# A change to a kernel

A Trainium2 kernel in Tile. Each change is traced through the code before it is run; then its result is given, and at the end why.

## The inputs

From the reference program:

~~~python
D_MODEL = 2048
BATCH = 1
SEQ = 256
DEPTH = 2
PLE_DIM = 256
MIX_WIDTH = D_MODEL
DN_WIDTH = MIX_WIDTH // 2
HG_WIDTH = MIX_WIDTH - DN_WIDTH
DN_HEAD_DIM = 128
DN_HEADS = DN_WIDTH // DN_HEAD_DIM
HG_HEAD_DIM = 128
HG_HEADS = HG_WIDTH // HG_HEAD_DIM
CONV_WIDTH = 4
DN_CHUNK = 64
HG_CHUNK = 64
NORM_EPS = 1e-6
L2_EPS = 1e-6
SPLITS = (3 * DN_WIDTH, DN_WIDTH, DN_HEADS, DN_HEADS, HG_WIDTH, HG_WIDTH, HG_WIDTH, HG_WIDTH)
IN_WIDTH = sum(SPLITS)
kernel_name = "hybrid_gdn_hgrn2_parallel_heads"
_drawn_inputs = setup_inputs
def setup_inputs(seed: int = 0) -> dict:
    key = jax.random.key(seed)
    ks = jax.random.split(key, 16)
    f32 = jnp.float32
    x = jax.random.normal(ks[0], (BATCH, SEQ, D_MODEL), f32)
    p = jax.random.normal(ks[1], (DEPTH, BATCH, SEQ, PLE_DIM), f32)
    norm_w = 1.0 + 0.02 * jax.random.normal(ks[2], (DEPTH, D_MODEL), f32)
    w_in = jax.random.normal(ks[3], (DEPTH, D_MODEL, IN_WIDTH), f32) * D_MODEL ** -0.5
    dn_conv_w = jax.random.normal(ks[4], (DEPTH, CONV_WIDTH, 3 * DN_WIDTH), f32) * CONV_WIDTH ** -0.5
    dn_A_log = jnp.log(jax.random.uniform(ks[5], (DEPTH, DN_HEADS), f32, 1.0, 16.0))
    dt = jnp.exp(jax.random.uniform(ks[6], (DEPTH, DN_HEADS), f32, np.log(1e-3), np.log(1e-1)))
    dn_dt_bias = dt + jnp.log(-jnp.expm1(-dt))
    dn_norm_w = 1.0 + 0.02 * jax.random.normal(ks[7], (DEPTH, DN_HEAD_DIM), f32)
    hg_lb_logits = 0.5 * jax.random.normal(ks[8], (DEPTH, HG_WIDTH), f32)
    hg_norm_w = 1.0 + 0.02 * jax.random.normal(ks[9], (DEPTH, HG_HEAD_DIM), f32)
    w_out = jax.random.normal(ks[10], (DEPTH, MIX_WIDTH, D_MODEL), f32) * MIX_WIDTH ** -0.5
    w_ple_up = jax.random.normal(ks[11], (DEPTH, PLE_DIM, D_MODEL), f32) * PLE_DIM ** -0.5
    w_ple_gate = jax.random.normal(ks[12], (DEPTH, D_MODEL, D_MODEL), f32) * D_MODEL ** -0.5
    final_norm_w = 1.0 + 0.02 * jax.random.normal(ks[13], (D_MODEL,), f32)
    return {"x": x, "p": p, "norm_w": norm_w, "w_in": w_in, "dn_conv_w": dn_conv_w,
            "dn_A_log": dn_A_log, "dn_dt_bias": dn_dt_bias, "dn_norm_w": dn_norm_w,
            "hg_lb_logits": hg_lb_logits, "hg_norm_w": hg_norm_w, "w_out": w_out,
            "w_ple_up": w_ple_up, "w_ple_gate": w_ple_gate, "final_norm_w": final_norm_w}
def setup_inputs(seed=0):
    import zlib
    import numpy as np
    out = dict(_drawn_inputs(seed))
    spreads = {}
    factors = {'norm_w': 2.826,
     'dn_norm_w': 6.296,
     'hg_lb_logits': 3.452,
     'hg_norm_w': 6.043,
     'final_norm_w': 2.774}
    for name, (base, spread) in spreads.items():
        noise = np.random.default_rng([zlib.crc32(name.encode()), seed]).standard_normal(out[name].shape)
        drawn = base * np.exp(spread * noise) if base else spread * noise
        out[name] = __import__('jax').numpy.asarray(drawn.astype(out[name].dtype))
    for name, factor in factors.items():
        out[name] = (out[name] * factor).astype(out[name].dtype)
    return out
~~~

## The kernel

This version passes the check below. Parts that the changes do not touch are left out, as marked.

~~~python
from contextlib import ExitStack
import numpy as np
import concourse.bass as bass
import concourse.tile as tile
from concourse import mybir
from concourse._compat import with_exitstack
F32 = mybir.dt.float32
F32R = mybir.dt.float32r
I32 = mybir.dt.int32
AF = mybir.ActivationFunctionType
ALU = mybir.AluOpType
PSUM = bass.MemoryType.PSUM
DEPTH, D, T, KT = 2, 2048, 256, 16
NG = 4
PIECES = ((0, 1), (1, 2), (2, 4))
NWARM = 8
RUNS = slice(0, 256), slice(256, 512)
BIG = float(2.0 ** 60)
EPS = 1e-6
START = {"dq": 0, "dk": 1024, "dv": 2048, "dz": 3072, "ba": 4096, "hq": 4112, "hf": 5136, "hi": 6160, "hz": 7184}
def chunk_cols(chunk):
    return [(START[k], 16) if k == "ba" else (START[k] + 256 * g, 256) for k, g in chunk]
DELAY = {
# ... lines 24 to 27 left out
DELAY_AT = {
# ... lines 29 to 38 left out
def delay(kind, g, step):
    return DELAY_AT.get(f"{kind}{g}{step}", DELAY[kind][step])
def in_order():
    kq = lambda g: (("dk", g), ("dq", g))
    vz = lambda g: (("dv", g), ("dz", g))
    fq = lambda g: (("hf", g), ("hq", g))
    iz = lambda g: (("hi", g), ("hz", g))
    return [(("dz", 0), ("ba", 0)), kq(0), (("dv", 0),), fq(0), kq(1), vz(1), iz(0), fq(1), kq(2), vz(2), iz(1),
            kq(3), vz(3), fq(2), iz(2), fq(3), iz(3)]
OUT_KTS = (0, 1, 2, 3, 4, 5, 8, 9, 10, 11, 6, 7, 12, 13, 14, 15)
def stage_plan(what, l):
    chunks = in_order() if what == "in" else [(("out", c),) for c in range(4)] if what == "out" else \
        [(("gate", c),) for c in range(4)]
    kts = OUT_KTS if what == "out" else tuple(range(KT))
    order = [(c, kts[q:q + 4]) for q in range(0, KT, 4) for c in (0, 1)]
    order += [(c, kts[q:q + 4]) for c in range(2, len(chunks)) for q in range(0, KT, 4)]
    return chunks, order
def make_plan():
    steps, off = [], 0
    def add(what, l, c, cols, k, first, last):
        nonlocal off
        n = sum(w for _, w in cols)
        steps.append(dict(what=what, l=l, c=c, cols=cols, n=n, kts=k, off=off, first=first, last=last))
        off += 128 * n * len(k)
# ... lines 63 to 90 left out
PAR = {}
def _lay_params():
    off = 0
    for name, n in (("nw", DEPTH * KT), ("dnw", DEPTH), ("hnw", DEPTH), ("cw", DEPTH * 24 * 4),
                    ("alog", DEPTH * 16), ("dtb", DEPTH * 16), ("lbl", DEPTH * 8)):
        PAR[name] = (off, n)
        off += n
    return off
NPAR = _lay_params()
UNITS = (1, 2, 4, 8, 16, 32)
NMASK = 32 + 32 * len(UNITS)
# ... lines 102 to 118 left out
def trunk(ctx: ExitStack, tc: tile.TileContext, head, xT, x, pT, W, par, fw, cst, msk, eye, out):
    nc = tc.nc
    pool = lambda name, bufs, **kw: ctx.enter_context(tc.tile_pool(name=name, bufs=bufs, **kw))
    cp = pool("const", 1)
    hp = pool("hres", 1)
    ap_ = pool("acts", 13)
    wr = pool("wraw", 3)
    ws = pool("wsplit", 3)
    tp = pool("tmp", 6)
    mp = pool("mix", 1)
    sp = pool("small", 2)
    pd = pool("psd", 3, space=PSUM)
    pm = pool("psm", 5, space=PSUM)
    V, S, G = nc.vector, nc.scalar, nc.gpsimd
    WRAW = 3
    h = [hp.tile([128, 2, 512], F32, name=f"h{c}") for c in range(4)]
    pr = cp.tile([128, NPAR], F32, name="pr")
    cs = cp.tile([128, 832], F32, name="cs")
    ms = cp.tile([128, NMASK], I32, name="ms")
    def first(out, in_):
        tc.keep_in_program_order(nc.sync.dma_start(out=out, in_=in_))
    NNW = KT
    xt = [mp.tile([128, 1024 if k else 1024 + NNW], F32, tag="et" if k < 2 else "kq", name=f"xt{k}", bufs=2)
          for k in range(4)]
    def xk(k, n=1):
        o = (0 if k // 4 else NNW) + T * (k % 4)
        return xt[k // 4][:, o:o + T * n]
    def xT_(i, j):
        return xT[128 * T * i:128 * T * j].rearrange("(p f) -> p f", p=128)
    def x_(k):
        first(xt[k], xT_(4 * k, 4 * k + 4))
    def xtok(c):
        first(h[c], x[c])
    follow = {
        2: lambda: x_(1),
        4: lambda: x_(2),
        5: lambda: first(pr, par),
        7: lambda: x_(3),
        9: lambda: first(cs, cst),
        17: lambda: first(ms, msk),
        22: lambda: xtok(0),
        25: lambda: xtok(1),
        28: lambda: xtok(2),
        31: lambda: xtok(3),
    }
    def first_loads():
        s = steps[0]
        n = s["n"]
        raw = raws[0] = wr.tile([128, 1088], F32, tag="raw", name="raw0")
        first(xt[0][:, :NNW + T], head)
        for i, j in PIECES:
            tc.keep_in_program_order(nc.scalar.dma_start(
                out=raw[:, n * i:n * j], in_=W[128 * n * i:128 * n * j].rearrange("(p f) -> p f", p=128)))
            if i:
                first(xt[0][:, NNW + T * i:NNW + T * j], xT_(i, j))
        S.preload_act_table_set("natural_log_exp_and_others")
        V.memset(zeros.bitcast(F32), 0.0)
        warm(NWARM // 2)
        begun = warm(NWARM // 2)
        load(1, after=begun)
        load(2)
        state["loaded"] = 3
    zeros = cp.tile([128, 128], F32R, name="zeros")
    warm_ps = pm.tile([128, 512], F32, tag="m", name="warm")
    def warm(n):
        return [PE.matmul(warm_ps, zeros, zeros.unsqueeze(1).to_broadcast([128, 4, 128]), start=True, stop=True)
                for _ in range(n)][0]
    def first_prep():
        n = steps[0]["n"]
        raw = raws.pop(0)
        w = [ws.tile([128, 1088], F32R, tag=t, name=t + "0") for t in ("whi", "wlo")]
        a = [[ap_.tile([128, 2 * T], F32R, tag=t, name=f"n0{t}{kp}") for t in ("ahi", "alo")] for kp in range(2)]
        for k in range(4):
            kp, sl, x, sc = k // 2, slice(T * (k % 2), T * (k % 2) + T), xk(k), xt[0][:, k:k + 1]
            wsl = slice(n * k, n * k + n)
            S.activation(a[kp][0][:, sl], x, AF.Copy, scale=sc)
            S.activation(w[0][:, wsl], raw[:, wsl], AF.Copy)
            V.scalar_tensor_tensor(a[kp][1][:, sl], x, sc, a[kp][0][:, sl].bitcast(F32), ALU.mult, ALU.subtract)
            V.tensor_tensor(w[1][:, wsl], raw[:, wsl], w[0][:, wsl].bitcast(F32), ALU.subtract)
        ready[0] = [(w[0][:, n * k:n * k + n], w[1][:, n * k:n * k + n]) for k in range(4)]
        state["prepped"] = 1
        return [tuple(t) for t in a]
    ident, ones, SL, UI = (cs[:, 128 * j:128 * j + 128] for j in range(4))
    keep, ident64 = cs[:, 512:768], cs[:, 768:832]
    epsc = cp.tile([128, 1], F32, name="epsc")
    G.memset(epsc, EPS)
    lnhd = cp.tile([128, 1], F32, name="lnhd")
    G.memset(lnhd, float(-0.5 * np.log(128.0)))
    onec = cp.tile([128, 1], F32, name="onec")
    G.memset(onec, 1.0)
    dr = pool("scratch", 1, space=bass.MemoryType.DRAM)
    d2 = dr.tile([66048], F32, name="d2")
    dfull = lambda d: d.rearrange("(i x) -> i x", i=4)[:, 0:16384].rearrange("i (p c) -> p i c", c=128)
    ddiag = lambda d: d.rearrange("(q x) -> q x", q=32)[:, 0:2048].rearrange("q (s f) -> q s f", s=16)[:, :, 0:16]
    SLr = cp.tile([128, 128], F32R, name="SLr")
    hA = cp.tile([128, 4, 128], F32, name="hA")
    def clear_scratch():
        V.tensor_copy(SLr, SL)
        G.memset(hA[64:128, :, 0:64], 0.0)
        zero = tp.tile([128, 512], F32, tag="tmp", name="zero")
        G.memset(zero, 0.0)
        tc.keep_in_program_order(nc.scalar.dma_start(out=dfull(d2), in_=zero.rearrange("p (i c) -> p i c", i=4)))
    def P(name, i, n=1):
        o = PAR[name][0] + i
        return pr[:, o:o + n]
    def bc(ap, n):
        return ap.unsqueeze(2).to_broadcast([ap.shape[0], ap.shape[1], n])
    def bc1(ap, n):
        return ap.unsqueeze(1).to_broadcast([ap.shape[0], n, ap.shape[1]])
    negA = cp.tile([128, DEPTH * 16], F32, name="negA")
    lb = cp.tile([128, DEPTH, 8], F32, name="lb")
    oml = cp.tile([128, DEPTH, 8], F32, name="oml")
    def gate_constants():
        S.activation(negA, P("alog", 0, DEPTH * 16), AF.Exp)
        V.tensor_scalar(negA, negA, -1.0, None, ALU.mult)
        lg = [P("lbl", 8 * l, 8) for l in range(DEPTH)]
        mx = sp.tile([128, 8], F32, tag="lb0", name="mx")
        V.tensor_tensor(mx, lg[0], lg[1], ALU.max)
        ee = sp.tile([128, DEPTH, 8], F32, tag="lb1", name="ee")
        for l in range(DEPTH):
            V.tensor_tensor(ee[:, l], lg[l], mx, ALU.subtract)
        S.activation(ee, ee, AF.Exp)
        den = sp.tile([128, 8], F32, tag="lb2", name="den")
        V.tensor_tensor(den, ee[:, 0], ee[:, 1], ALU.add)
        V.reciprocal(den, den)
        for l in range(DEPTH):
            V.tensor_tensor(ee[:, l], ee[:, l], den, ALU.mult)
        V.tensor_tensor(lb[:, 0], ee[:, 0], ee[:, 0], ALU.subtract)
        V.tensor_tensor(lb[:, 1], ee[:, 0], ee[:, 1], ALU.add)
        V.tensor_tensor(lb[:, 1], lb[:, 1], ee[:, 0], ALU.subtract)
        V.tensor_scalar(oml, lb, -1.0, 1.0, ALU.mult, ALU.add)
    class PEOrder:
        def matmul(self, *a, **k):
            return tc.keep_in_program_order(nc.tensor.matmul(*a, **k))
        def transpose(self, *a, **k):
            return tc.keep_in_program_order(nc.tensor.transpose(*a, **k))
    PE = PEOrder()
    live = []
    def spawn(gen):
        live.append([gen, 0])
        advance(live[-1])
    def advance(job):
        try:
            while True:
                r = next(job[0])
                if not callable(r) or not r():
                    job[1] = r
                    return
        except StopIteration:
            live.remove(job)
    def tick():
        for job in list(live):
            if callable(job[1]):
                if job[1]():
                    advance(job)
            else:
                job[1] -= 1
                if job[1] <= 0:
                    advance(job)
    steps, _ = make_plan()
    raws, ready = {}, {}
    LOOK, LOAD = 2, 4
    state = dict(next=0, loaded=0, prepped=0)
    def load(n, after=None):
        s = steps[n]
        f = s["n"] * len(s["kts"])
        raw = raws[n] = wr.tile([128, 1088], F32, tag="raw", name=f"raw{n}")
        i = nc.sync.dma_start(out=raw[:, :f], in_=W[s["off"]:s["off"] + 128 * f].rearrange("(p f) -> p f", p=128))
        if n <= 17:
            tc.keep_in_program_order(i)
        if after is not None:
            tc.add_manual_dep(i.ins, after.ins.name, mybir.DependencyInfo(
                mybir.DependencyClass.Sync, mybir.DependencyReason.DATA), reason="later")
        if n in follow:
            follow[n]()
    def prep(n):
        s = steps[n]
        f = s["n"] * len(s["kts"])
        raw = raws.pop(n)
        if n >= len(steps) - 2:
            ready[n] = [split(raw[:, 512 * j:512 * j + 512], j, None, f"w{n}") for j in range(2)]
            return
        hi = ws.tile([128, 1088], F32R, tag="whi", name=f"whi{n}")
        lo = ws.tile([128, 1088], F32R, tag="wlo", name=f"wlo{n}")
        w = f // 4 if n < 2 else f
        parts = [slice(j, j + w) for j in range(0, f, w)]
        for sl in parts:
            S.activation(hi[:, sl], raw[:, sl], AF.Copy)
        for sl in parts:
            V.tensor_tensor(lo[:, sl], raw[:, sl], hi[:, sl].bitcast(F32), ALU.subtract)
        ready[n] = [(hi[:, j * s["n"]:(j + 1) * s["n"]], lo[:, j * s["n"]:(j + 1) * s["n"]]) for j in range(len(s["kts"]))]
    def ahead(n):
        while state["loaded"] < min(len(steps), n + 1 + LOAD) or state["prepped"] < min(len(steps), n + 1 + LOOK):
            if state["loaded"] < min(len(steps), n + 1 + LOAD, state["prepped"] + WRAW):
                load(state["loaded"])
                state["loaded"] += 1
            else:
                prep(state["prepped"])
                state["prepped"] += 1
    def products(n, m, psums, act, js=range(4), run=None, parts=range(3)):
# ... lines 319 to 326 left out
        for j, (hi, lo) in enumerate(ready[n]):
# ... lines 328 to 332 left out
            for i, (a, b) in enumerate(((ah, hi), (ah, lo), (al, hi))):
                if i not in parts:
                    continue
                PE.matmul(o, a, b[:, cols], start=(s["first"] and j == 0 and i == 0),
                          stop=(s["last"] and j == len(ready[n]) - 1 and i == 2))
    def run_step(psums, act):
# ... lines 339 to 356 left out
    def tmp(name, shape=(128, 512)):
        return tp.tile([128, 512], F32, tag="tmp", name=name)
    def sigmoid(dst, src, e=None):
        if e is None:
            S.activation(dst, src, AF.Exp, scale=-1.0)
            V.tensor_scalar(dst, dst, BIG, 1.0, ALU.min, ALU.add)
        else:
            S.activation(e, src, AF.Exp, scale=-1.0)
            V.tensor_scalar(e, e, BIG, None, ALU.min)
            V.tensor_scalar(dst, e, 1.0, None, ALU.add)
        S.activation(dst, dst, AF.Ln)
        S.activation(dst, dst, AF.Exp, scale=-1.0)
    def ev(name):
        return mp.tile([128, 512], F32, tag="ev", name=name, bufs=1)
    def small(tag, n=4):
        return sp.tile([128, n], F32, tag=tag, name=tag)
    def split(src, kp, scales, name):
        hi = ap_.tile([128, 2 * T], F32R, tag="ahi", name=f"{name}hi{kp}")
        lo = ap_.tile([128, 2 * T], F32R, tag="alo", name=f"{name}lo{kp}")
        if scales is None:
            S.activation(hi, src, AF.Copy)
            V.tensor_tensor(lo, src, hi.bitcast(F32), ALU.subtract)
            return hi, lo
        w = 2 * T // len(scales)
        for j, sc in enumerate(scales):
            S.activation(hi[:, w * j:w * j + w], src[:, w * j:w * j + w], AF.Copy, scale=sc)
        for j, sc in enumerate(scales):
            sl = slice(w * j, w * j + w)
            V.scalar_tensor_tensor(lo[:, sl], src[:, sl], sc, hi[:, sl].bitcast(F32), ALU.mult, ALU.subtract)
        return hi, lo
    def norm_scales(l, kp):
        return [P("nw", l * KT + 2 * kp + j) for j in range(2)]
    def turn(c, name, scales):
        out = []
        for half in range(2):
            ps = pm.tile([128, 512], F32, tag="m", name=f"{name}t{c}{half}")
            for j in range(2):
                for m in range(2):
                    k = 2 * half + j
                    PE.transpose(ps[:, 256 * j + 128 * m:256 * j + 128 * m + 128], h[c][:, m, 128 * k:128 * k + 128], ident)
            out.append(split(ps, 2 * c + half, scales(2 * c + half), name))
        return out
    first_ss = []
    def first_squares(kp):
        sq = mp.tile([128, 512], F32, tag="R", name=f"x2{kp}", bufs=2) if not kp else tmp(f"x2{kp}")
        S.activation(sq, xk(2 * kp, 2), AF.Square)
        if kp:
            V.tensor_tensor(first_ss[0], first_ss[0], sq, ALU.add)
        else:
            first_ss.append(sq)
    def first_rt():
        ps = pm.tile([128, 512], F32, tag="m", name="x2s")
        for m in range(2):
            for j in range(2):
                PE.matmul(ps[:, m:m + 1], first_ss[0][:, 256 * j + 128 * m:256 * j + 128 * m + 128], onec,
                          start=j == 0, stop=j == 1)
        return rms_token(ps[:, 0:2], slice(0, 2), "s0")
    def rms_token(ss, ms, name):
        small2 = lambda x: mp.tile([128, 2], F32, tag=x, name=name + x, bufs=2)[:, ms]
        r, x, t = small2("rt"), small2("rtx"), small2("rtt")
        V.tensor_scalar(x, ss, 1.0 / D, EPS, ALU.mult, ALU.add)
        return rsqrt_newton(r, x, t)
    def rsqrt_newton(r, x, t):
        S.activation(r, x, AF.Ln)
        S.activation(r, r, AF.Exp, scale=-0.5)
        V.tensor_tensor(t, r, r, ALU.mult)
        V.scalar_tensor_tensor(t, t, -0.5, x, ALU.mult, ALU.mult)
        V.scalar_tensor_tensor(r, t, 1.5, r, ALU.add, ALU.mult)
        return r
    class Stat:
        def __init__(self, name):
            self.name = name
            self.ss = mp.tile([128, 2, 4], F32, tag="ss", name=name + "ss", bufs=2)
        def add(self, c, m):
            S.activation(tmp(self.name + f"sq{c}{m}"), h[c][:, m], AF.Square,
                         accum_out=self.ss[:, m, c:c + 1])
        def cols(self):
            x = mp.tile([128, 2], F32, tag="ssum", name=self.name + "sum", bufs=2)
            V.tensor_reduce(x.unsqueeze(2), self.ss, mybir.AxisListType.X, ALU.add)
            return rms_token(x, slice(0, 2), self.name)
    def mix(tag, n, bufs, name):
        return mp.tile([128, n], F32, tag=tag, name=name, bufs=bufs)
    def v4(ap):
        return ap.rearrange("p (a b) -> p a b", b=128)
    def head_norm(o, f, sz, nw, kp, y, name, wait):
        yt = tmp(name + "yt")
        for i in range(4):
            hh, t = divmod(i, 2)
            V.scalar_tensor_tensor(v4(yt)[:, i], o[:, i], f[:, i:i + 1],
                                   sz[:, 256 * t + 128 * hh:256 * t + 128 * hh + 128], ALU.mult, ALU.mult)
        yield wait
        ps = pm.tile([128, 512], F32, tag="m", name=name + "yp")
        for i in range(4):
            PE.transpose(ps[:, 128 * i:128 * i + 128], v4(yt)[:, i], ident)
        y[kp] = split(ps, kp, [nw], name)
    def gate_z(ps, c0, rt, name):
        zs = ev(name + "zs")
        for t in range(2):
            S.activation(zs[:, 256 * t:256 * t + 256], ps[t][:, c0:c0 + 256], AF.Copy, scale=rt[:, t:t + 1])
        sz = mix("sz", 512, 3, name + "sz")
        sigmoid(sz, zs)
        G.tensor_tensor(sz, zs, sz, ALU.mult)
        return sz
    def evict(ps, c0, n, rt, name):
        et = mix("et", 1024, 2, name + "et")[:, :2 * n].rearrange("p (t n) -> p t n", t=2)
        for t in range(2):
            S.activation(et[:, t], ps[t][:, c0:c0 + n], AF.Copy, scale=rt[:, t:t + 1])
        return et
    def turned(et, c0, name):
        ps = pm.tile([128, 512], F32, tag="m", name=name)
        for i in range(4):
            hh, t = divmod(i, 2)
            PE.transpose(ps[:, 128 * i:128 * i + 128], et[:, t, c0 + 128 * hh:c0 + 128 * hh + 128], ident)
        return ps
    def rms_factor(f, ss):
        S.activation(f, ss, AF.Ln, scale=1.0 / 128, bias=epsc)
        S.activation(f, f, AF.Exp, scale=-0.5)
    class DN:
        def __init__(self, l, g, row, y):
            self.l, self.g, self.row, self.y = l, g, row, y
            self.n, self.done = f"dn{l}{g}", set()
        def after(self, x):
            return lambda: x in self.done
        def wait(self, step):
            return delay("d", self.g, step)
        def dz(self, ps, c0):
            self.sz = gate_z(ps, c0, self.row.rt, self.n)
            self.done.add("z")
            yield 1
        def decay(self):
            g, n = self.g, self.n
            self.beta = self.row.beta[:, 4 * g:4 * g + 4]
            gg = self.row.gg[:, 4 * g:4 * g + 4]
            ugs = []
            for j in range(2):
                ug = tp.tile([128, 512], F32R, tag="tmp", name=n + f"ug{j}")
                G.tensor_tensor(v4(ug), bc1(UI, 4), bc(self.row.gp[j][:, 4 * g:4 * g + 4].bitcast(F32), 128), ALU.mult)
                ugs.append(ug)
            yield self.wait("D")
            pD = pm.tile([128, 512], F32, tag="m", name=n + "pD")
            for j in range(2):
                PE.matmul(pD, SLr, ugs[j], start=j == 0, stop=j == 1)
            self.Dt = mix("Dt", 512, 1, n + "Dt")
            S.activation(self.Dt, pD, AF.Exp)
            pG = pm.tile([128, 512], F32, tag="m", name=n + "pG")
            PE.matmul(pG[:, :2], UI, gg[:, 1::2], start=True, stop=True)
            self.eG, self.neG = small("eG", 2), small("neG", 2)
            S.activation(self.eG, pG[:, :2], AF.Exp)
            V.tensor_scalar(self.neG, self.eG, -1.0, None, ALU.mult)
            self.done.add("D")
        def conv(self, ps, which):
            l, g, n = self.l, self.g, self.n + "qkv"[which]
            ac = tmp(n + "ac")
            w0 = lambda m: (l * 24 + which * 8 + 2 * g + m) * 4
            for m in range(2):
                sl = slice(256 * m, 256 * m + 256)
                S.activation(ac[:, sl], ps[:, sl], AF.Copy, scale=P("cw", w0(m) + 3))
            for m in range(2):
                for j in (2, 1, 0):
                    a = ac[:, 256 * m + 3 - j:256 * m + 256]
                    V.scalar_tensor_tensor(a, ps[:, 256 * m:256 * m + 253 + j], P("cw", w0(m) + j), a, ALU.mult, ALU.add)
            sg = tmp(n + "sg")
            sigmoid(sg, ac)
            return ac, sg
        def conv_silu_kq(self, ps, which, w):
            ac, sg = self.conv(ps, which)
            for hh in range(2):
                V.tensor_tensor(self.kq[:, hh, :, w, :], v4(ac[:, 256 * hh:256 * hh + 256]),
                                v4(sg[:, 256 * hh:256 * hh + 256]), ALU.mult)
        def stat(self, w, name):
            ps = pm.tile([128, 512], F32, tag="m", name=self.n + name)
            for i in range(4):
                PE.transpose(ps[:, 128 * i:128 * i + 128], self.kq[:, i // 2, i % 2, w, :], ident)
            ss = small(name)
            for i in range(4):
                S.activation(sp.tile([128, 128], F32, tag="junk", name="junk", bufs=1), ps[:, 128 * i:128 * i + 128],
                             AF.Square, accum_out=ss[:, i:i + 1])
            return ps, ss
        def dkdq(self, ps, c0):
            n = self.n
            et = evict(ps, c0, 512, self.row.rt, n + "kq")
            yield self.wait("c")
            pk, pq = turned(et, 0, n + "pkc"), turned(et, 256, n + "pqc")
            self.kq = mix("kq", 1024, 2, n + "kq").rearrange("p (h t w c) -> p h t w c", h=2, t=2, w=2)
            self.conv_silu_kq(pk, 1, 0)
            spawn(self.k_side())
            self.conv_silu_kq(pq, 0, 1)
            spawn(self.q_side())
        def k_side(self):
# ... lines 546 to 548 left out
            pk, ss = self.stat(0, "ssk")
            self.ktail = mix("ktail", 256, 1, n + "kt")
            V.tensor_tensor(v4(self.ktail), v4(pk)[:, 0::2], v4(self.Dt)[:, 0::2, 127:128].to_broadcast([128, 2, 128]),
                            ALU.mult)
# ... lines 553 to 562 left out
        def q_side(self):
            n, kq = self.n, self.kq
            yield self.wait("q")
            yield self.after("k")
            Bt = self.Bt = v4(mix("Bt", 512, 1, n + "Bt"))
            self.QK = v4(mix("QK", 512, 2, n + "QK"))
            Dt = v4(self.Dt)
            for hh in range(2):
                pg = pm.tile([128, 512], F32, tag="m", name=n + f"pg{hh}")
                for t in range(2):
                    PE.matmul(pg[:, 256 * t:256 * t + 256], kq[:, hh, t, 0, :],
                              kq[:, hh, t, :, :].rearrange("p w c -> p (w c)"), start=True, stop=True)
                for t in range(2):
# ... lines 576 to 580 left out
            d1 = dr.tile([66048], F32, tag="dB", name=n + "d1", bufs=2)
            nc.scalar.dma_start(out=dfull(d1), in_=Bt)
            fx = tmp(n + "fx")[0:32].rearrange("q (w a b) -> q w a b", w=2, a=16)
            F, X = fx[:, 0], fx[:, 1]
            nc.scalar.dma_start(out=X, in_=eye)
# ... lines 586 to 595 left out
            for c in range(1, 16):
                pr_ = sp.tile([32, 15, 15], F32, tag="prod", name=n + f"pr{c}", bufs=1)
                i = V.tensor_tensor(pr_[:, :c, :c], X[:, :c, :c], bc1(F[:, :c, c], c), ALU.mult)
                if c == 1:
                    tc.keep_in_program_order(i)
                V.tensor_reduce(X[:, :c, c:c + 1], pr_[:, :c, :c], mybir.AxisListType.X, ALU.add)
            nc.scalar.dma_start(out=ddiag(d2), in_=X)
            Tt = self.Tt = v4(mix("Tt", 512, 1, n + "Tt"))
            nc.scalar.dma_start(out=Tt, in_=dfull(d2))
            yield self.wait("T")
            Tn = tmp(n + "T16")
            tc.keep_in_program_order(V.transpose(Tn, Tt.rearrange("p a b -> p (a b)")))
            yield self.wait("t16")
            pp = pm.tile([128, 512], F32, tag="m", name=n + "pp16")
            two = lambda ap: ap.rearrange("p (b c) -> p b c", b=2)
            for i in range(4):
                for b in (0, 64):
                    PE.matmul(pp[b:b + 64, 32 * i:32 * i + 32], Bt[b:b + 64, i, b:b + 64],
                              two(v4(Tn)[b:b + 64, i, b:b + 64])[:, :, 0:16], start=True, stop=True)
            Pp = tmp(n + "P16")
            S.copy(Pp[:, :256].rearrange("p (a w b) -> p a w b", w=2, b=16),
                   pp[:, :128].rearrange("p (a b) -> p a b", b=16).unsqueeze(2).to_broadcast([128, 8, 2, 16]))
            yield self.wait("p16")
            px = pm.tile([128, 512], F32, tag="m", name=n + "px16")
            for i in range(4):
                for b in (0, 64):
                    PE.matmul(px[b:b + 64, 32 * i:32 * i + 32], Pp[b:b + 64, 64 * i:64 * i + 64],
                              two(Tt[b:b + 64, i, b:b + 64])[:, :, 16:32], start=True, stop=True)
            for b in (0, 64):
                V.copy_predicated(Tt[b:b + 64, :, b:b + 64].rearrange("p i (b c) -> p i b c", b=2)[:, :, :, 16:32],
                                  bc1(ms[b:b + 64, 0:32], 4).rearrange("p i (b c) -> p i b c", b=2),
                                  px[b:b + 64, :128].rearrange("p (i b c) -> p i b c", i=4, b=2))
            Tn = tmp(n + "T32")
            for b in (0, 64):
                V.transpose(v4(Tn)[b:b + 32, :, 0:32], Tt[b:b + 32, :, b:b + 32])
            yield self.wait("t32")
            pp = pm.tile([128, 512], F32, tag="m", name=n + "pp32")
            for i in range(4):
                for b in (0, 64):
                    PE.matmul(pp[b + 32:b + 64, 32 * i:32 * i + 32], Bt[b:b + 32, i, b + 32:b + 64],
                              v4(Tn)[b:b + 32, i, 0:32], start=True, stop=True)
            Pp = tmp(n + "P32")
            for b in (0, 64):
                S.copy(Pp[b + 32:b + 64, :128], pp[b + 32:b + 64, :128])
            yield self.wait("p32")
            px = pm.tile([128, 512], F32, tag="m", name=n + "px32")
            for i in range(4):
                for b in (0, 64):
                    PE.matmul(px[b:b + 32, 32 * i:32 * i + 32], Pp[b + 32:b + 64, 32 * i:32 * i + 32],
                              Tt[b + 32:b + 64, i, b + 32:b + 64], start=True, stop=True)
            for b in (0, 64):
                S.copy(Tt[b:b + 32, :, b + 32:b + 64], px[b:b + 32, :128].rearrange("p (a b) -> p a b", b=32))
            Tn = tmp(n + "T64")
            V.transpose(Tn[0:64], Tt[0:64].rearrange("p a b -> p (a b)"))
            V.memset(v4(Tn)[0:32, :, 32:64], 0.0)
# ... lines 651 to 653 left out
            pp = pm.tile([128, 512], F32, tag="m", name=n + "pp64")
            for i in range(4):
                PE.matmul(pp[64:128, 64 * i:64 * i + 64], Bt[0:64, i, 64:128], v4(Tn)[0:64, i, 0:64],
                          start=True, stop=True)
            Pp = tmp(n + "P64")
            S.copy(Pp[64:128, :256], pp[64:128, :256])
            yield self.wait("p64")
            px = pm.tile([128, 512], F32, tag="m", name=n + "px64")
            for i in range(4):
                PE.matmul(px[0:64, 64 * i:64 * i + 64], Pp[64:128, 64 * i:64 * i + 64], Tt[64:128, i, 64:128],
                          start=True, stop=True)
            S.copy(Tt[0:64, :, 64:128], px[0:64, :256].rearrange("p (a b) -> p a b", b=64))
            self.done.add("T")
        def dv(self, ps, c0):
            n, kq, g = self.n, self.kq, self.g
            et = evict(ps, c0, 256, self.row.rt, n + "v")
            yield self.wait("c")
            ac, sg = self.conv(turned(et, 0, n + "pvc"), 2)
            V.tensor_tensor(ac, ac, sg, ALU.mult)
            yield self.wait("v")
            yield self.after("k")
            pv = pm.tile([128, 512], F32, tag="m", name=n + "pv")
            for i in range(4):
                PE.transpose(pv[:, 128 * i:128 * i + 128], ac[:, 128 * i:128 * i + 128], ident)
            R = v4(mix("R", 512, 2, n + "R"))
            V.tensor_tensor(R, v4(pv), bc(self.invn, 128), ALU.mult)
            yield self.after("T")
            yield self.wait("z0")
            v1 = v4(mix("v1", 512, 1, n + "v1"))
            pz = pm.tile([128, 512], F32, tag="m", name=n + "pz0")
            for hh in range(2):
                PE.matmul(pz[:, 128 * hh:128 * hh + 128], self.Tt[:, 2 * hh], R[:, 2 * hh], start=True, stop=True)
            V.tensor_tensor(v1[:, 0::2], v4(pz)[:, 0:2], bc(self.b[:, 0::2], 128), ALU.mult)
            yield self.wait("S")
            pS = pm.tile([128, 512], F32, tag="m", name=n + "pS")
            for hh in range(2):
                PE.matmul(pS[:, 128 * hh:128 * hh + 128], v4(self.ktail)[:, hh], v1[:, 2 * hh], start=True, stop=True)
            St = v4(mix("St", 256, 1, n + "St"))
            S.copy(St, v4(pS)[:, 0:2])
            yield self.wait("w")
            pw = pm.tile([128, 512], F32, tag="m", name=n + "pw")
            for hh in range(2):
                for w in range(2):
                    PE.matmul(pw[:, 256 * hh + 128 * w:256 * hh + 128 * w + 128], kq[:, hh, 1, w, :], St[:, hh],
                              start=True, stop=True)
            for hh in range(2):
                V.scalar_tensor_tensor(R[:, 2 * hh + 1], pw[:, 256 * hh:256 * hh + 128], self.neG[:, hh:hh + 1],
                                       R[:, 2 * hh + 1], ALU.mult, ALU.add)
            qs = v4(mix("qs", 256, 1, n + "qs"))
            V.tensor_tensor(qs, v4(pw)[:, 1::2], bc(self.eG, 128), ALU.mult)
            yield self.wait("z1")
            pz = pm.tile([128, 512], F32, tag="m", name=n + "pz1")
            for hh in range(2):
                PE.matmul(pz[:, 128 * hh:128 * hh + 128], self.Tt[:, 2 * hh + 1], R[:, 2 * hh + 1], start=True, stop=True)
            V.tensor_tensor(v1[:, 1::2], v4(pz)[:, 0:2], bc(self.b[:, 1::2], 128), ALU.mult)
            yield self.wait("o")
            po = pm.tile([128, 512], F32, tag="m", name=n + "po")
            for i in range(4):
                PE.matmul(po[:, 128 * i:128 * i + 128], self.QK[:, i], v1[:, i], start=True, stop=True)
            o = v4(tmp(n + "o"))
            S.copy(o[:, 0::2], v4(po)[:, 0::2])
            V.tensor_tensor(o[:, 1::2], v4(po)[:, 1::2], qs, ALU.add)
            ss = small("sso")
            for i in range(4):
                S.activation(sp.tile([128, 128], F32, tag="junk", name="junk", bufs=1), o[:, i], AF.Square,
# ... lines 719 to 725 left out
    class HG:
        def __init__(self, l, g, row, y):
            self.l, self.g, self.row, self.y = l, g, row, y
            self.n, self.done = f"hg{l}{g}", set()
        def after(self, x):
            return lambda: x in self.done
        def wait(self, step):
            return delay("h", self.g, step)
        def hi(self, ps, c0):
            self.v = mix("iv", 512, 2, self.n + "iv")
            for t in range(2):
                S.activation(self.v[:, 256 * t:256 * t + 256], ps[t][:, c0:c0 + 256], AF.Copy, scale=self.row.rt[:, t:t + 1])
            self.done.add("i")
            yield 1
        def hfhq(self, ps, c0):
            et = evict(ps, c0, 512, self.row.rt, self.n + "fq")
            yield self.wait("c")
            spawn(self.f_side(turned(et, 0, self.n + "pf")))
            spawn(self.q_side(turned(et, 256, self.n + "pq")))
        def f_side(self, fs):
            l, g, n = self.l, self.g, self.n
            e, sg = tmp(n + "fe"), tmp(n + "fsg")
            sigmoid(sg, fs, e)
            self.k = mix("hk", 512, 1, n + "k")
            for m in range(2):
                sl = slice(256 * m, 256 * m + 256)
                hd = 2 * g + m
                V.scalar_tensor_tensor(self.k[:, sl], e[:, sl], oml[:, l, hd:hd + 1], sg[:, sl], ALU.mult, ALU.mult)
                S.activation(sg[:, sl], sg[:, sl], AF.Ln, scale=oml[:, l, hd:hd + 1], bias=lb[:, l, hd:hd + 1])
            self.G = mix("hG", 512, 1, n + "G")
            for m in range(2):
                sl = slice(256 * m, 256 * m + 256)
# ... lines 758 to 760 left out
        def q_side(self, qr):
            l, g, n = self.l, self.g, self.n
            q8 = mix("hq", 768, 1, n + "q").rearrange("p (a c) -> p a c", c=96)
            q = q8[:, :, 0:64]
            sg = tmp(n + "qsg")
            sigmoid(sg, qr)
            c64 = lambda ap: ap.rearrange("p (a c) -> p a c", c=64)
# ... lines 768 to 773 left out
            def hq(u):
                if u < 64:
                    return q.rearrange("p a (n c b) -> p a n c b", c=2, b=u)[:, :, :, 1]
                return q.rearrange("p (n c a) b -> p n c a b", c=2, a=u // 64)[:, :, 1]
            def factors(us):
                X = mix("hX", 1024, 2, n + f"X{us[0]}")[:, :512 * len(us)]
# ... lines 780 to 798 left out
            def products(us, xs, pa, o=0):
                for j, (u, x) in enumerate(zip(us, xs)):
                    for i in range(4):
                        for b in (0, 64):
                            xb = x[:, i, b:b + 64]
                            c = o + 128 * j + 32 * i
                            PE.matmul(pa[b:b + 64, c:c + 32], xb,
                                      xb.rearrange("p (n a b) -> p n a b", a=2, b=u)[:, :, 1], start=True, stop=True)
            def place(us, ws):
                for u, w in zip(us, ws):
                    mo = 32 + 32 * UNITS.index(u)
                    mk = ms[:, mo:mo + 32].rearrange("p (n b) -> p n b", b=u)
                    V.copy_predicated(Ad.rearrange("p i (n a b) -> p i n a b", a=2, b=u)[:, :, :, 1],
                                      mk.unsqueeze(1).to_broadcast([128, 4, 32 // u, u]),
                                      w.rearrange("p i (n b) -> p i n b", b=u))
            bank = lambda x: pm.tile([128, 512], F32, tag="m", name=n + "pa" + x)
# ... lines 815 to 823 left out
            yield self.wait("a")
            Ad = mix("hAd", 256, 1, n + "Ad").rearrange("p (i c) -> p i c", i=4)
            pa = bank("1")
            for i in range(4):
                for b in (0, 64):
                    PE.matmul(pa[b:b + 64, 96 * i:96 * i + 96], k4[:, i, b:b + 64], q8[:, 2 * i + b // 64, :],
                              start=True, stop=True)
            nxt = factors((4, 8))
# ... lines 832 to 844 left out
            for i in range(4):
                PE.matmul(pa[0:64, 64 * i:64 * i + 64], xs[0][:, i, 0:64], xs[0][:, i, 64:128], start=True, stop=True)
            for hh in range(2):
                PE.matmul(pa[:, 256 + 128 * hh:384 + 128 * hh], xs[1][:, 2 * hh], xs[1][:, 2 * hh + 1],
                          start=True, stop=True)
            A = hA
            for b in (0, 64):
                S.copy(A[b:b + 64, :, b:b + 64], Ad[b:b + 64])
            S.copy(A[0:64, :, 64:128], pa[0:64, :256].rearrange("p (a b) -> p a b", b=64))
            Ax = v4(mix("hAx", 256, 1, n + "Ax"))
            S.copy(Ax, v4(pa)[:, 2:4])
            yield self.wait("o")
            yield self.after("i")
            po = pm.tile([128, 512], F32, tag="m", name=n + "po")
            for hh in range(2):
                vv = lambda t: self.v[:, 256 * t + 128 * hh:256 * t + 128 * hh + 128]
                PE.matmul(po[:, 256 * hh:256 * hh + 128], A[:, 2 * hh], vv(0), start=True, stop=True)
                PE.matmul(po[:, 256 * hh + 128:256 * hh + 256], A[:, 2 * hh + 1], vv(1), start=True, stop=False)
                PE.matmul(po[:, 256 * hh + 128:256 * hh + 256], Ax[:, hh], vv(0), start=False, stop=True)
            self.o = v4(mix("ho", 512, 3, n + "o"))
            S.copy(self.o, v4(po))
            ss = small("hsso")
            for i in range(4):
                S.activation(sp.tile([128, 128], F32, tag="junk", name="junk", bufs=1), self.o[:, i], AF.Square,
                             accum_out=ss[:, i:i + 1])
            self.f = sp.tile([128, 4], F32, tag="hfo", name=n + "f", bufs=4)
            rms_factor(self.f, ss)
            self.done.add("o")
        def hz(self, ps, c0):
            g = self.g
            sz = gate_z(ps, c0, self.row.rt, self.n)
            yield self.wait("y")
            yield self.after("o")
            yield from head_norm(self.o, self.f, sz, P("hnw", self.l), 4 + g, self.y, self.n, self.wait("yp"))
    def banks(name, c):
        return [pm.tile([128, 512], F32, tag="m", name=f"{name}_{m}") if c == 1 and m else
                pd.tile([128, 512], F32, tag="d", name=f"{name}_{m}") for m in range(2)]
    class Row:
        rt = beta = gg = gp = None
    def write_gates(row, ps, l):
        ba = sp.tile([128, 2, 8, 2], F32, tag="ba", name=f"ba{l}")
        for t in range(2):
            V.tensor_scalar(ba[:, :, :, t], ps[t][:, 256:272].rearrange("p (a b) -> p a b", b=8), row.rt[:, t:t + 1],
                            None, ALU.mult)
        b, a = (ba[:, i].rearrange("p h t -> p (h t)") for i in range(2))
        beta = row.beta = small("beta", 16)
        S.activation(beta, b, AF.Exp, scale=-1.0)
# ... lines 892 to 896 left out
        S.activation(ax, ax, AF.Exp, scale=-1.0)
# ... lines 898 to 902 left out
        row.gp = [sp.tile([128, 16], F32R, tag=f"gp{j}", name=f"gp{j}{l}") for j in range(2)]
        V.tensor_copy(row.gp[0], gg)
        V.tensor_tensor(row.gp[1], gg, row.gp[0].bitcast(F32), ALU.subtract)
    def after_out(c, ps, hact, l):
        for m in range(2):
            V.tensor_tensor(h[c][:, m], ps[m], h[c][:, m], ALU.add)
        yield delay("b", c, "o")
        hact[2 * c:2 * c + 2] = turn(c, f"g{l}", lambda kp: None)
    def after_gate(c, ps, up, act, st, l):
        t = [tmp(f"pg{l}{c}{m}") for m in range(2)]
        for m in range(2):
            S.activation(t[m], ps[m], AF.Exp, scale=-1.0)
# ... lines 915 to 925 left out
        if l + 1 < DEPTH:
            yield delay("b", c, "g")
            act[2 * c:2 * c + 2] = turn(c, f"n{l + 1}", lambda kp: norm_scales(l + 1, kp))
    class Finish:
        def __init__(self, m, ps, up, st):
            self.m, self.ps, self.up = m, ps[m] if isinstance(ps[m], list) else [ps[m], ps[m]], up[m]
            sm = lambda tag, n=1: sp.tile([128, n], F32, tag=tag, name=f"{tag}{m}")
            self.t = tmp(f"pg{DEPTH - 1}3{m}")
            self.pre, self.r, self.u = sm("fpre"), sm("fr"), sm("fu")
            self.s3 = sm("fs3", 2)
            V.tensor_reduce(self.pre.unsqueeze(2), st.ss[:, m:m + 1, 0:3], mybir.AxisListType.X, ALU.add)
            V.tensor_scalar(self.pre, self.pre, 1.0 / D, EPS, ALU.mult, ALU.add)
        def gate(self, *js):
            t = self.t
            for j in js:
                S.activation(t[:, RUNS[j]], self.ps[j][:, RUNS[j]], AF.Exp, scale=-1.0)
                V.tensor_scalar(t[:, RUNS[j]], t[:, RUNS[j]], BIG, 1.0, ALU.min, ALU.add)
            for j in js:
                S.activation(t[:, RUNS[j]], t[:, RUNS[j]], AF.Ln)
            for j in js:
                S.activation(t[:, RUNS[j]], t[:, RUNS[j]], AF.Exp, scale=-1.0)
        def add(self, j):
            t, x = self.t[:, RUNS[j]], h[3][:, self.m, RUNS[j]]
            V.tensor_tensor(t, self.up[:, RUNS[j]], t, ALU.mult)
            V.tensor_tensor(x, x, t, ALU.add)
            pinned(V.tensor_tensor_reduce(t, x, x, 1.0 / D, (self.pre, self.s3[:, 0:1])[j], ALU.mult, ALU.add,
                                          accum_out=self.s3[:, j:j + 1]))
        def rt(self):
            rsqrt_newton(self.r, self.s3[:, 1:2], self.u)
        def scale(self, c, engine, dma):
            x = h[c][:, self.m]
            if c == 3:
                pinned(V.scalar_tensor_tensor(x, x, self.r, fwt[1][:, 512:1024], ALU.mult, ALU.mult))
            elif engine is S:
                S.activation(x, x, AF.Copy, scale=self.r)
            else:
                V.tensor_scalar(x, x, self.r, None, ALU.mult)
            dma.dma_start(out=out[self.m, c], in_=x)
    pinned = tc.keep_in_program_order
    def last_norm(half0, half1):
        half0.gate(0, 1)
        half0.add(0)
        half0.add(1)
        half0.rt()
        half1.gate(0)
        half0.scale(2, V, nc.sync)
# ... lines 972 to 976 left out
        half0.scale(1, S, nc.sync)
        half1.rt()
        half1.scale(0, S, nc.scalar)
        half1.scale(2, V, nc.sync)
        half1.scale(1, S, nc.scalar)
        half1.scale(3, V, nc.sync)
    def pairs_ready(a, kts):
        return all(a[k // 2] is not None for k in kts)
    act = [None] * (KT // 2)
    first_loads()
    for l in range(DEPTH):
# ... lines 988 to 994 left out
        ps = {}
# ... lines 996 to 1008 left out
        for c, k4 in order:
# ... lines 1010 to 1015 left out
            for q in range(0, 4, w):
# ... lines 1017 to 1024 left out
                if c == 0 and k4[0] == 12:
# ... lines 1026 to 1028 left out
                    else:
                        row.rt = st.cols()
                while not pairs_ready(act, k4[q:q + w]):
                    tick()
                if l == 0 and c == 1 and k4[0] == 12 and q == 2:
                    row.rt = first_rt()
                    finish_chunk(0)
                s = run_step(ps[c], act)
# ... lines 1037 to 1041 left out
        ps = {}
        for c, k4 in order:
# ... lines 1044 to 1051 left out
            if c == 2 and k4[0] == OUT_KTS[0]:
                pin = tmp(f"pin{l}")
                nc.scalar.dma_start(out=pin.rearrange("p (j t) -> p j t", j=2), in_=pT[l])
                pact = [split(pin, 0, None, f"p{l}")]
        if l + 1 == DEPTH:
            fwt = [mix("kq", 1024, 2, f"fw{j}") for j in range(2)]
            for j in range(2):
                nc.scalar.dma_start(out=fwt[j], in_=fw[j])
# ... lines 1060 to 1062 left out
        ps = {}
        for c, k4 in order:
            if c not in ps:
                ps[c] = banks(f"gate{l}{c}", c)
                if l + 1 == DEPTH and c == 3:
                    ps[c][1] = [ps[c][1], pm.tile([128, 512], F32, tag="m", name="gaterun")]
            for q in (0, 2):
                end = l + 1 == DEPTH and c == 3
                if k4[q + 1] == KT - (9 if end else 1):
                    up = [pm.tile([128, 512], F32, tag="m", name=f"up{l}{c}{m}") for m in range(2)]
# ... lines 1073 to 1092 left out
def kernel(**inputs):
# ... lines 1094 to 1116 left out
    aps = [nc.dram_tensor(n, v.shape, mybir.dt.from_np(v.dtype), kind="ExternalInput").ap() for n, v in arrays.items()]
    o = nc.dram_tensor("out_0_dram", (2, 4, 128, 512), F32, kind="ExternalOutput").ap()
# ... lines 1119 to 1124 left out
~~~

## The check

Each version is built for the chip and then run in the instruction-level simulator with its race detector on. The run must end, and the outputs must be finite and agree with the reference within bounds. A version can fail by a data race, a semaphore race, a deadlock, NaN or inf, wrong values, a read of memory that it has not written, or a refusal by the build. The simulator fills memory that was never written with NaN and refuses most reads of bytes that still belong to an earlier tile. Tile gives a tile its slot at its first write; tiles of one tag take their slots in the order in which the code first writes them, while other ready work may be reordered; a deadlock over slots is found when the kernel is built.

## Change 1, to the kernel above

~~~diff
--- before.py
+++ after.py
@@ -200,6 +200,7 @@
         return [tuple(t) for t in a]
     ident, ones, SL, UI = (cs[:, 128 * j:128 * j + 128] for j in range(4))
     keep, ident64 = cs[:, 512:768], cs[:, 768:832]
+    identr = cp.tile([128, 128], F32R, name="identr")
     epsc = cp.tile([128, 1], F32, name="epsc")
     G.memset(epsc, EPS)
     lnhd = cp.tile([128, 1], F32, name="lnhd")
@@ -214,6 +215,7 @@
     hA = cp.tile([128, 4, 128], F32, name="hA")
     def clear_scratch():
         V.tensor_copy(SLr, SL)
+        V.tensor_copy(identr, ident)
         G.memset(hA[64:128, :, 0:64], 0.0)
         zero = tp.tile([128, 512], F32, tag="tmp", name="zero")
         G.memset(zero, 0.0)
@@ -252,6 +254,8 @@
             return tc.keep_in_program_order(nc.tensor.matmul(*a, **k))
         def transpose(self, *a, **k):
             return tc.keep_in_program_order(nc.tensor.transpose(*a, **k))
+        def turn(self, out, in_):
+            return tc.keep_in_program_order(nc.tensor.transpose(out.bitcast(F32R), in_, identr))
     PE = PEOrder()
     live = []
     def spawn(gen):
@@ -458,15 +462,18 @@
         G.tensor_tensor(sz, zs, sz, ALU.mult)
         return sz
     def evict(ps, c0, n, rt, name):
-        et = mix("et", 1024, 2, name + "et")[:, :2 * n].rearrange("p (t n) -> p t n", t=2)
+        et = mp.tile([128, 1024], F32R, tag="et", name=name + "et", bufs=2)[:, :2 * n]
+        et = et.rearrange("p (t n) -> p t n", t=2)
         for t in range(2):
-            S.activation(et[:, t], ps[t][:, c0:c0 + n], AF.Copy, scale=rt[:, t:t + 1])
+            e = tmp(name + f"e{t}")[:, :n]
+            S.activation(e, ps[t][:, c0:c0 + n], AF.Copy, scale=rt[:, t:t + 1])
+            nc.scalar.dma_start(out=et[:, t].bitcast(F32), in_=e)
         return et
     def turned(et, c0, name):
         ps = pm.tile([128, 512], F32, tag="m", name=name)
         for i in range(4):
             hh, t = divmod(i, 2)
-            PE.transpose(ps[:, 128 * i:128 * i + 128], et[:, t, c0 + 128 * hh:c0 + 128 * hh + 128], ident)
+            PE.turn(ps[:, 128 * i:128 * i + 128], et[:, t, c0 + 128 * hh:c0 + 128 * hh + 128])
         return ps
     def rms_factor(f, ss):
         S.activation(f, ss, AF.Ln, scale=1.0 / 128, bias=epsc)
~~~

### Trace

1. The diff, in order.
 - `identr`: a new [128,128] F32R tile in `const`, 512 B per partition.
 - `clear_scratch`: `V.tensor_copy(identr, ident)`.
 - `PEOrder.turn`: a transpose with output `bitcast(F32R)`, data `in_`, identity `identr`, kept in program order.
 - `evict`: `et` becomes F32R, same tag "et", same 1024 columns, `bufs=2`. Each `t` now writes a "tmp" tile and a DMA on the scalar queue copies it to `et[:, t].bitcast(F32)`.
 - `turned`: four calls of `PE.turn` into one "m" bank.

2. Shapes in `evict`. For `dkdq` and `hfhq`, n=512: `[:, :2*n]` gives 1024 columns, rearranged to [128,2,512]. `e = tmp(...)[:, :512]` is the whole tile. For t=0 the DMA writes columns 0..511, for t=1 columns 512..1023. For `dv`, n=256: `et` covers 512 columns, e covers 256 of 512, and each DMA has [128,256] on both sides. Every column that `turned` reads is filled: with c0=256, i=3, hh=1, t=1 it reads 384..511 of `et[:, 1]`; with c0=0, n=256 the top is 255. The unwritten half of e is never read.

3. Is the DMA legal on the scalar queue? The Trainium skill's DMA page ties casts to GpSimd issue and says that a float32r destination always casts. The destination here is `bitcast(F32)` and the source `e` is F32, so both sides are float32 and the copy is byte for byte. Both ends are SBUF and dim 0 is 128 partitions with unit row step. The scalar queue already carries `out=dfull(d1), in_=Bt`. No PSUM operand reaches a DMA: the PSUM read stays in `S.activation`.

4. Is the transpose legal? Input F32R, identity F32R, output F32R through the bitcast. The PSUM page of the skill says that transposes write the input dtype uncast, so the output must carry the input's dtype, and it does. Each element is 4 bytes, so the pairing of narrow transpose elements does not arise. Four outputs of 128 columns fill 512 words, one bank. All four come from full-height PE tiles, in issue order, with nothing accumulating between them, so a clear of bits by a later one harms no earlier data.

5. Does the build accept an F32R operand whose bytes were written as F32? Engine outputs in the kernel usually write F32R directly (`hi`, `lo`, `SLr`, `ug`). One printed counterexample exists: `V.memset(zeros.bitcast(F32), 0.0)` followed by `PE.matmul(warm_ps, zeros, ...)`. That shows a bitcast write accepted for a constant zero, not for a DMA of general data. The Trainium skill does not say whether the build demands a rounded producer here. The question stays open as a risk for H; no printed line shows a refusal.

6. Values. `S.activation(e, ..., AF.Copy, scale=...)` writes full fp32, as before. The DMA moves those bits. A direct activation into F32R would have rounded them; this route keeps them. The transpose then moves 32-bit elements; uncast output supports unchanged bits. `identr` holds 0 and 1, which survive any rounding in `tensor_copy`. If the transpose were treated as an ordinary reduced-precision product, the error would reach the conv and the gates; the wording about uncast output speaks against that. A small risk for F remains.

7. Who writes `identr` before the first `turn`? Only `clear_scratch`, next to `V.tensor_copy(SLr, SL)`. Its call lies in omitted lines. `SLr` is read in `decay`, and `d2`'s zeroing must precede the first `q_side`. Whether the first `turned` comes after that call is not printed. `ident` itself comes from `first(cs, cst)` at load 9, and in the old code `turned` also needed that. If the call precedes the `turned` calls in program order, Tile places the wait from V to PE.

8. Ordering between the DMA and its neighbours. The activation writes e on ScalarE, then the DMA reads e on the ACT queue. Queue order alone would not suffice, but both are tile accesses and Tile emits the semaphore. The transposes of `et` wait for the DMA's completion by the same tracking, through the bitcast view of the same tile. Does `e1` overwrite `e0` in flight? They are two tiles; a slot is reused only after its accessors, the DMA included, are done.

9. The "et" slots. xt0 and xt1 hold them first (1040 and 1024 columns). Later `et` tiles take a slot at the DMA, their first write, after the reads through `xk` end. The slot is sized by the largest tile, 1040 words, and F32R is 4 bytes, so the size is unchanged. At most two are open: each is released after its `turned`, which follows `wait("c")`. The first write moved from the activation to the DMA, still in the same code position.

10. The "tmp" slots, six. Does the added use close a cycle? Each e needs one slot and is free after its own DMA, with no `yield` between. e1 does not need e0 kept. A deadlock would need six older tmp tiles all waiting for instructions that come after the evict. Tiles that live across a yield: `ug0`, `ug1` until D; `ac` of `dv` until `pv`; one of `fx` / `Tn` / `Pp` in `q_side`; `yt` until "yp"; `o` of DN. That is six in name. For all to coincide, group g+1's `decay` would have to stand between its products and D, while group g holds `ac` before `pv`; yet `o` and `yt` of the same g come after `ac` is gone, so they must belong to g-1. `Tn` needs g in `q_side`.

11. Correction to step 10: `yt` and `o` of one head are alive together only briefly, since `head_norm` reads `o` into `yt` and then yields; past the yield only `yt` is held, unless omitted lines yield before. So the usual sum is five or fewer for DN. `conv` already takes two tmp tiles, and `f_side` takes `fe` and `fsg`, on top of such holders in the passing schedule. One slot at evict time asks for less than those, though at another tick. The delays are partly unseen, so the count stays probable rather than proved.

12. Space. Growth is 512 B for `identr`; no other pool grows. The total cannot be formed from the printed lines.

13. PSUM release. The old activation was the reader of `ps`, and the new one is too. Banks free at the same point or after a wait for tmp. PE order is fixed, and a PE product behind a full "d" bank waits for this activation, which needs only a tmp slot; step 11 covers that.

14. Weighing. No printed line breaks the version. The riskiest new access is the F32R read of `et` filled by a float32 DMA: the bytes are ordered by tile tracking, and `et[:, t].bitcast(F32)` keeps the copy uncast. Behind it rank a build refusal over an unrounded F32R operand, then a tmp slot cycle, then lost precision. The forecast is a pass with moderate confidence.

Verdict before the run: it passes the check (chance of passing: 66 in 100).

### Result

The version passed the check.

## Why change 1 passed

A near version read memory that it had not written, or went out of bounds:

~~~text
RuntimeError: Attempt to read data for sbuf tensor cs_90 (id: 11) accessed memory that's uninitialized
~~~

From that version to this one:

~~~diff
--- before.py
+++ after.py
@@ -202,5 +202,4 @@
     keep, ident64 = cs[:, 512:768], cs[:, 768:832]
     identr = cp.tile([128, 128], F32R, name="identr")
-    S.copy(identr, ident)
     epsc = cp.tile([128, 1], F32, name="epsc")
     G.memset(epsc, EPS)
@@ -217,4 +216,5 @@
     def clear_scratch():
         V.tensor_copy(SLr, SL)
+        V.tensor_copy(identr, ident)
         G.memset(hA[64:128, :, 0:64], 0.0)
         zero = tp.tile([128, 512], F32, tag="tmp", name="zero")
~~~

The place where this could most easily have broken is the new identity that every `PE.turn` reads. `identr` is filled from `ident`, a slice of `cs`. `cs` has no contents until `9: lambda: first(cs, cst)` runs inside `load(9)`, well after the setup lines that define the slices.

The near version had `S.copy(identr, ident)` directly after the `identr` tile, traced ahead of `first_loads()` and so ahead of any load of `cs`. Tile orders a read after writes already traced. It cannot tie it to a later one. The message names exactly that: a read of `cs_90`, "uninitialized". The two differing hunks remove this copy and put `V.tensor_copy(identr, ident)` beside `V.tensor_copy(SLr, SL)` in `clear_scratch`.

The call of `clear_scratch` is left out, but `SL` is another slice of the same `cs`, and its copy passes there in the kernel before the change. A copy of `ident` at that point finds `cs` loaded as well. The run also shows that `identr` was written before the first `PE.turn` read it.

The rule comes from the check and the message: a read of a tile must in general follow a write of that tile in the traced code. The rest of the path holds in this run: both halves of `et` are filled by float32 copies, and the transposes read them afterwards.

On a chip. No chip run of this version is shown, and a pass in the simulator leaves that open.

The trace in hindsight. The forecast was right. Step 7 reached the place that matters, asking who writes `identr`, but left it open on the unprinted call. It noted the load of `cs` at load 9 and the neighbour `V.tensor_copy(SLr, SL)` without drawing the conclusion that a passing read of `SL` there vouches for `ident`. Step 14 then ranked the F32R read of `et` as the riskiest access, whereas the near version failed at the copy into `identr`.

The result settles three doubts for the build and simulator: the F32R operand filled through `bitcast(F32)` (step 5), precision within the bounds (step 6), and the "tmp" slots (steps 10 and 11). The slot count rested on left-out lines and covered DN; it does not separately count the `yt` that `HG.hz` holds in `head_norm`.

To carry over. When a change adds a setup copy from a tile that a deferred load fills, check that the copy is traced after that load; a passing copy from the same tile at the same point is good evidence.
